# A change to a kernel

A Trainium2 kernel in Tile. Each change is traced through the code before it is run; then its result is given, and at the end why.

## The inputs

From the reference program:

~~~python
D_MODEL = 1024
BATCH = 1
SEQ = 256
DEPTH = 1
D_RNN = 1024
RNN_BLOCKS = 8
RNN_BW = D_RNN // RNN_BLOCKS
CONV_W = 4
LRU_C = 8.0
N_HEADS = 8
HEAD_DIM = 128
D_ATTN = N_HEADS * HEAD_DIM
MOBA_BLOCK = 256
MOBA_TOPK = 3
Q_CHUNK = 32
N_BRANCH = 2
D_FF = 2816
FFN_CONV_W = 3
D_IN = 2 * D_RNN + 3 * D_ATTN + N_BRANCH * D_MODEL
EPS = 1e-6
NEG = -1e30
HEAD_DIM_2 = 64
N_HEADS_NA = 8
N_HEADS_DIL = 8
D_NA = N_HEADS_NA * HEAD_DIM_2
D_DIL = N_HEADS_DIL * HEAD_DIM_2
D_MIX = D_NA + D_DIL
GRID_W = 64
NA_ROWS_MAX = 8
NA_COLS = 16
DIL_CONFIGS = ((128, 1), (512, 4), (2048, 16))
Q_BLOCK = 128
PEER_HEADS = 8
PEER_NKEYS = 128
PEER_N = PEER_NKEYS * PEER_NKEYS
PEER_DKEY = 256
PEER_TOPK = 16
PEER_TOKEN_BLOCK = 128
CTX_LEN = 256
N_MIXERS = 3
HY_ORDER = 2
HY_FILTER_WIDTH = 64
HY_EMB_DIM = 33
HY_INNER_MLPS = 2
HY_DECAY_TARGET = 1e-2
HY_SHORT_DECAY_PCT = 0.3
HY_LONG_DECAY_PCT = 1.5
RW_HEAD_DIM = 64
RW_HEADS = D_MODEL // RW_HEAD_DIM
RW_GN_EPS = 64e-5
FN_GROUPS = 8
def setup_inputs(seed=0):
    out = dict(first_inputs(seed))
    for name, value in second_inputs(seed + 1).items():
        if name != "x":
            out[name + "_2"] = value
    for name, value in third_inputs(seed + 2).items():
        if name != "x":
            out[name + "_3"] = value
    return out
def setup_inputs(seed=0):
    import zlib
    import numpy as np
    out = dict(_drawn_inputs(seed))
    spreads = {}
    factors = {'norm1_g': 3.472,
     'b_r': 8.0,
     'b_i': 8.0,
     'q_norm_g': 5.955,
     'k_norm_g': 6.458,
     'ffn_conv_b': 15.369,
     'norm1_g_2': 3.96,
     'na_rpb_2': 8.59,
     'out_norm_na_g_2': 188.239,
     'out_norm_dil_g_2': 165.548,
     'hy_b_in_3': 3.725,
     'hy_conv_b_3': 3.845,
     'hy_f_freq_3': 8.0,
     'hy_b_out_3': 3.934,
     'norm2_g': 4.511,
     'norm2_g_2': 27.751}
    for name, (base, spread) in spreads.items():
        noise = np.random.default_rng([zlib.crc32(name.encode()), seed]).standard_normal(out[name].shape)
        drawn = base * np.exp(spread * noise) if base else spread * noise
        out[name] = __import__('jax').numpy.asarray(drawn.astype(out[name].dtype))
    for name, factor in factors.items():
        out[name] = (out[name] * factor).astype(out[name].dtype)
    return out
~~~

## The kernel

This version passes the check below. Parts that the changes do not touch are left out, as marked.

~~~python
import math
from contextlib import ExitStack
import ml_dtypes
import numpy as np
import concourse.bass as bass
import concourse.tile as tile
from concourse import mybir
from concourse._compat import with_exitstack
F32 = mybir.dt.float32
F32R = mybir.dt.float32r
BF16 = mybir.dt.bfloat16
I32 = mybir.dt.int32
# ... lines 13 to 31 left out
class K:
    RING = 5
    SPLIT = 3
    def __init__(self, ctx, tc, a):
        self.tc, self.nc, self.a = tc, tc.nc, a
        nc = tc.nc
        self.const = ctx.enter_context(tc.tile_pool(name="const", bufs=1))
        self.dram = ctx.enter_context(tc.tile_pool(name="dram", bufs=1, space=DRAM))
        self.ps = tc.alloc_tile_pool(name="ps", bufs=4, space=PSUM, reuse_waits="tile")
# ... lines 41 to 43 left out
        self.ident = self.const.tile([128, 128], F32, name="ident")
        nc.scalar.dma_start(self.ident, a["ident"])
# ... lines 46 to 62 left out
    def mm(self, name="mm"):
        return self.ps.tile([128, 512], F32, name=name, tag="mm", bufs=self.banks)
    def acc(self, name="ac"):
        return self.ps.tile([128, 512], F32, name=name, tag="ac", bufs=4)
    def start(self, items):
        self.items = items
        self.loaded, self.done = 0, 0
        self.raw, self.parts = {}, []
# ... lines 71 to 78 left out
    def _process(self, wait=False, lower=None):
        nc, i = self.nc, self.done
        self._load(i + 1)
        raw, f = self.raw.pop(i), self.items[i][1]
        self.done += 1
        if f is not None:
            f(raw)
            return
        hi = self.split_p.tile([128, 1024], F32R, name="whi")
        lo = self.split_p.tile([128, 1024], F32R, name="wlo")
        nc.scalar.activation(hi, raw, AF.Copy)
        self.parts.append((hi, lo))
# ... lines 91 to 96 stand in the diff
        if self.consume_first:
            self.settle()
        while self.done < len(self.items) and (not self.parts or self.done < n and len(self.parts) < m):
            self._process()
        self._load(self.done + self.RING)
        self.settle()
        for _ in range(self.bg_rate):
            if self.bg:
                self.bg.pop(0)()
        return self.parts.pop(0)
    def ahead(self, n):
        self.still = False
        while len(self.parts) < n:
            self._process(lower=self.nc.gpsimd if self.parts else None)
    def drain_raw(self):
        while self.done < len(self.items) and self.items[self.done][1] is not None:
            self._process()
    def later(self, f, *args):
        self.post.append(lambda: f(*args))
    def settle(self):
        post, self.post = self.post, []
        for f in post:
            f()
    def flush(self):
        while self.bg:
            self.bg.pop(0)()
    def mm3(self, out, lhs, rhs, start, stop):
        nc = self.nc
        nc.tensor.matmul(out, lhs[0], rhs[0], start=start, stop=False)
        nc.tensor.matmul(out, lhs[0], rhs[1], start=False, stop=False)
        nc.tensor.matmul(out, lhs[1], rhs[0], start=False, stop=stop)
    def cols_of(self, hT, out):
        w = self.get()
        for c in range(8):
            self.mm3(out, [z[:, c * 128:c * 128 + 128] for z in w], [z[:, c] for z in hT], c == 0, c == 7)
    def pair(self, hT):
        p = self.mm().rearrange("p (n t) -> p n t", n=2)
        for nt in range(2):
            self.cols_of(hT, p[:, nt])
        return p
    def rows_part(self, ps, hT, q, n=8):
        w = self.get()
        for t in range(2):
            for j in range(2):
                c = 2 * q + j
                self.mm3(ps[t], [z[:, c, t * 128:t * 128 + 128] for z in hT],
                         [z[:, j * 512:j * 512 + 512] for z in w], c % n == 0, c % n == n - 1)
    def rows_of(self, hT, after=None):
        ps = [self.mm(), self.mm()]
# ... lines 146 to 150 left out
    def rsqrt(self, pool, v, n, name):
        nc = self.nc
        t = pool.tile([128, 2, n], F32, name="rs" + name)
        y, u = t[:, 0], t[:, 1]
        cols = [(v[:, i:i + 1], y[:, i:i + 1], u[:, i:i + 1]) for i in range(n)] if n <= 2 else [(v, y, u)]
        f = -2.0 ** (-13 / 27)
        seed = 0x5F3759DF - 2 ** 31 + math.log2(-f) * 2 ** 23
        for v, y, u in cols:
            nc.vector.tensor_scalar(y.bitcast(I32), v.bitcast(I32), -0.5, float(round(seed)), op0=ALU.mult, op1=ALU.add)
        for _ in range(3):
            for v, y, u in cols:
                if n <= 2:
                    nc.vector.scalar_tensor_tensor(u, y, y, v, op0=ALU.mult, op1=ALU.mult)
                else:
                    nc.vector.tensor_mul(u, y, y)
                    nc.vector.tensor_mul(u, u, v)
            for v, y, u in cols:
                nc.vector.scalar_tensor_tensor(y, u, -3.0 * f * f, y, op0=ALU.add, op1=ALU.mult)
            f = -2 * f ** 3
        return t[:, 0]
    def rms(self, pool, x, name, n=1024, junk=None):
        nc = self.nc
        sv = pool.tile([128, 2, 2], F32, name="ss" + name)
        ss, v = sv[:, 0], sv[:, 1]
        if junk is None:
            junk = pool.tile([128, 1024], F32, name="junk", bufs=1)
        for t in range(2):
            nc.scalar.activation(junk[:, :n], x[:, t], AF.Square, accum_out=ss[:, t:t + 1])
        nc.vector.tensor_scalar(v, ss, 1.0 / n, 1e-6, op0=ALU.mult, op1=ALU.add)
        return self.rsqrt(pool, v, 2, name)
    def square(self, t, h, junk):
        if t == h == 0:
            self.ss = self.const.tile([128, 2, 2], F32, name="ssf")
        self.nc.scalar.activation(junk, self.x[:, t, 512 * h:512 * h + 512], AF.Square,
                                  accum_out=self.ss[:, h, t:t + 1])
    def rms_x(self, pool, name):
        nc = self.nc
        v = pool.tile([128, 2], F32, name="v" + name)
        nc.vector.tensor_add(v, self.ss[:, 0], self.ss[:, 1])
        nc.vector.tensor_scalar(v, v, 1.0 / 1024, 1e-6, op0=ALU.mult, op1=ALU.add)
        return self.rsqrt(pool, v, 2, name)
    def norm_of(self, pool, x, eps, name, st=None):
# ... lines 193 to 203 left out
        return mv, self.rsqrt(pool, v, 2, "l" + name)
    def layer_norm(self, pool, x, xn, eps, name):
        nc = self.nc
        mv, r = self.norm_of(pool, x, eps, name)
        for t in range(2):
            nc.vector.tensor_scalar(xn[:, t], x[:, t], mv[:, t, 0:1], r[:, t:t + 1], op0=ALU.subtract, op1=ALU.mult)
    def parts_of(self, hi, lo, src):
        self.nc.scalar.activation(hi, src, AF.Copy)
        self.nc.vector.tensor_sub(lo, src, hi)
    def keep_warm(self, p, n):
        for _ in range(n):
            self.nc.tensor.transpose(p[:, 0:128], self.ident, self.ident)
    def transposed(self, hT, xn, scale, shift=None, tmp=None, pairs=range(4), warm=0):
        nc = self.nc
        def full(n, c):
            return tmp[n] if isinstance(tmp, list) else tmp[:, c]
        hi, lo = hT
        todo = []
        for c2 in pairs:
            p = self.mm()
            if c2 == pairs[0]:
                self.keep_warm(p, warm)
            for j in range(4):
                c, t = 2 * c2 + j // 2, j % 2
                nc.tensor.transpose(p[:, j * 128:j * 128 + 128], xn[:, t, c * 128:c * 128 + 128], self.ident)
# ... lines 229 to 232 left out
            if shift is None:
                for c, src in cs:
                    if scale is None:
                        nc.scalar.activation(hi[:, c], src, AF.Copy)
                        nc.vector.tensor_sub(lo[:, c], src, hi[:, c])
                    else:
                        nc.scalar.activation(hi[:, c], src, AF.Copy, scale=scale(c))
                        nc.vector.scalar_tensor_tensor(lo[:, c], src, scale(c), hi[:, c], op0=ALU.mult,
                                                       op1=ALU.subtract)
                continue
            for i in range(0, 6, 2):
                for n in (i, i + 1):
                    if n < 4:
                        c, src = cs[n]
                        if n % 2:
                            nc.scalar.activation(full(n, c), src, AF.Identity, scale=scale(c), bias=shift(c))
                        else:
                            nc.vector.tensor_scalar(full(n, c), src, scale(c), shift(c), op0=ALU.mult, op1=ALU.add)
                for n in (i - 2, i - 1):
                    if n >= 0:
                        c = cs[n][0]
                        nc.scalar.activation(hi[:, c], full(n, c), AF.Copy)
                        nc.vector.tensor_sub(lo[:, c], full(n, c), hi[:, c])
    def split_tile(self, pool, shape, name, bufs=None):
        return (pool.tile(shape, F32R, name=name + "h", bufs=bufs), pool.tile(shape, F32R, name=name + "l", bufs=bufs))
    def row(self, pool, src, name, n=1024, **kw):
        t = pool.tile([128, n], F32, name=name, **kw)
        self.nc.scalar.dma_start(t, src.to_broadcast([128, n]))
        return t
    def modulation(self, pool, which, c, w, b):
# ... lines 263 to 266 left out
        def silu():
            nc.scalar.activation(th, c, AF.Tanh, scale=0.5)
# ... lines 269 to 271 left out
        def total(s):
            if s not in state:
                return
            z, o = state.pop(s)
            p = self.mm()
# ... lines 277 to 281 left out
        def use(s, ch):
            def f(raw):
# ... lines 284 to 294 left out
                if ch == 7:
                    self.later(self.later, total, s)
# ... lines 297 to 300 left out
def spread(weights, raw, first=0):
    p, n, m = [], 0, len(weights) - first
    for i, z in enumerate(weights):
        p.append((z, None))
        while i >= first and n < len(raw) * (i - first + 1) // m:
# ... lines 306 to 333 left out
def block1(k, last):
# ... lines 335 to 337 left out
    sm = tc.alloc_tile_pool(name="b1s", bufs=2, reuse_waits="tile")
# ... lines 339 to 342 left out
    def normed(r, xn, g, warm):
        for t in range(2):
            nc.vector.tensor_scalar_mul(xn[:, t], x[:, t], r[:, t:t + 1])
        k.ahead(2)
        hT = k.split_tile(p1, [128, 8, 256], "hT")
        k.transposed(hT, xn, lambda c: k.col(g, c), warm=warm)
        return hT
    xn = tok(big("xn"))
    hT = normed(k.rms(p1, x, "n1", junk=xn[:, 0]), xn, "norm1_g", 26)
# ... lines 352 to 355 left out
    def softplus0():
        nc.scalar.activation(spt[:, 0], lam, AF.Abs)
        nc.scalar.activation(spt[:, 1], spt[:, 0], AF.Exp, scale=-1.0)
# ... lines 359 to 382 left out
    def x_post(r, p):
        u = up[r % 2]
        nc.scalar.activation(u[:, :, 3:259], p, AF.Copy)
# ... lines 386 to 392 left out
        def rest():
            conv(1)
            s = slice(2 * r, 2 * r + 2)
            k.later(k.parts_of, xas[0][:, s], xas[1][:, s], xa[:, s])
        conv(0)
        k.later(rest)
    def rnn_gate(g, r, w):
        s = slice(2 * r, 2 * r + 2)
        p = k.mm().rearrange("p (n t) -> p n t", n=2)
# ... lines 402 to 419 left out
    def qk_norm(raw, T, rows):
        ss = sm.tile([128, 16], F32, name="qss")
# ... lines 422 to 432 left out
        def scale(t):
# ... lines 434 to 442 left out
    def qk_transpose(raw, T, g):
        for h2 in range(4):
# ... lines 445 to 448 left out
            nc.scalar.activation(T[:, 2 * h2:2 * h2 + 2], p.rearrange("p (h t) -> p h t", h=2), AF.Copy,
                                 scale=k.col(g))
# ... lines 451 to 469 left out
    for s in range(2):
# ... lines 471 to 486 left out
        k.later(qk_norm, raw, T, None if s else rq)
    qT, kT = Ts
    yas = k.split_tile(p1, [128, 8, 256], "yR")
    def ya_post(r, p):
        s = slice(2 * r, 2 * r + 2)
        ge = sm.tile([128, 2, 256], F32, name="th")
        nc.scalar.activation(ge, p, AF.Gelu_apprx_tanh)
        k.later(ya_mul, s, ge)
    def ya_mul(s, ge):
        nc.vector.tensor_mul(om[:, s], om[:, s], ge)
        k.later(k.parts_of, yas[0][:, s], yas[1][:, s], om[:, s])
    for r in range(4):
        k.later(ya_post, r, k.pair(hT))
# ... lines 500 to 509 left out
    def softmax(h, p):
# ... lines 511 to 520 left out
        for t, (u0, u1) in enumerate(spans):
            nc.scalar.activation(s[:, u0:u1], s[:, u0:u1], AF.Exp, bias=nm[:, t:t + 1], accum_out=z[:, t:t + 1])
# ... lines 523 to 526 left out
    def weigh(s):
        pt = k.acc()
        for j in range(3):
            nc.tensor.transpose(pt[:, j * 128:j * 128 + 128], s[:, j * 128:j * 128 + 128], k.ident)
        sT = sm.tile([128, 384], F32, name="at_T")
        nc.scalar.activation(sT, pt[:, :384], AF.Copy)
        return sT
    def values(h, sT):
        py = k.acc()
        nc.tensor.matmul(py[:, 0:256], v[:, 0, h * 128:h * 128 + 128], sT[:, 0:256], start=True, stop=False)
        nc.tensor.matmul(py[:, 128:256], v[:, 1, h * 128:h * 128 + 128], sT[:, 256:384], start=False, stop=True)
        k.later(k.parts_of, ybs[0][:, h], ybs[1][:, h], py[:, :256])
    gates = [big("gate0"), big("gate1")]
    def gate_post(r, p):
        nc.scalar.activation(gates[r // 4][:, 2 * (r % 4):2 * (r % 4) + 2], p, AF.Tanh, scale=0.5)
    prob = {}
    for r in range(8):
        p = k.mm().rearrange("p (n t) -> p n t", n=2)
# ... lines 545 to 547 left out
        ps = scores(r)
# ... lines 549 to 552 left out
        k.later(gate_post, r, p)
    mgs = k.split_tile(p1, [128, 8, 256], "hT")
    def merge(s, r, p):
# ... lines 556 to 558 left out
        else:
            nc.vector.scalar_tensor_tensor(g, g, 1.0, p, op0=ALU.add, op1=ALU.mult)
            nc.vector.tensor_add(g0, g0, g)
            u = slice(2 * r, 2 * r + 2)
            k.later(k.parts_of, mgs[0][:, u], mgs[1][:, u], g0)
    for s, y in ((0, yas), (1, ybs)):
        for r in range(4):
            p = k.pair(y)
# ... lines 567 to 570 left out
            k.later(merge, s, r, p)
    junk = up[0][:, :, 3:259]
    def x_add(r, ps, f):
        for t in range(2):
            xs = x[:, t, r * 512:r * 512 + 512]
            nc.vector.scalar_tensor_tensor(xs, ps[t], f, xs, op0=ALU.mult, op1=ALU.add)
            k.square(t, r, junk)
    k.settle()
    k.settle()
    for r in range(2):
        ps = [k.mm(), k.mm()]
# ... lines 582 to 584 left out
        k.later(x_add, r, ps, 0.5)
    k.settle()
    sm.release()
    pa.release()
    pb = tc.alloc_tile_pool(name="b1b", bufs=2, reuse_waits="tile")
    xn = pb.tile([128, 2, 1024], F32, name="xn", bufs=1)
    hT = normed(k.rms_x(p1, "n2"), xn, "norm2_g", 35)
    accs = [k.acc() for _ in range(4)]
    def down(r):
        act = acts[r]
        for j in range(2):
            wd = k.get()
            for t in range(2):
                for n in range(2):
                    k.mm3(accs[2 * t + n], [z[:, j, t * 128:t * 128 + 128] for z in act],
                          [z[:, n * 512:n * 512 + 512] for z in wd], r == 0 and j == 0, r == 10 and j == 1)
    def up_post(r, p, cv):
        u = up[r % 2]
        nc.scalar.activation(u[:, :, 3:259], p, AF.Copy)
# ... lines 604 to 610 left out
        k.later(nc.scalar.activation, cv, cv, AF.Gelu_apprx_tanh)
    def gate_mul(r, p, cv):
        nc.vector.tensor_mul(cv, cv, p)
        acts[r] = k.split_tile(pb, [128, 2, 256], "act")
        k.later(k.parts_of, acts[r][0], acts[r][1], cv)
    acts = {}
    for r in range(11):
        cv = pb.tile([128, 2, 256], F32, name="cv")
        k.later(up_post, r, k.pair(hT), cv)
        k.later(gate_mul, r, k.pair(hT), cv)
        if r:
            down(r - 1)
    k.settle()
    k.settle()
# ... lines 625 to 627 left out
    for t in range(2):
        for n in range(2):
            xs = x[:, t, n * 512:n * 512 + 512]
            nc.vector.tensor_add(xs, accs[2 * t + n], xs)
# ... lines 632 to 642 left out
class Columns:
    def __init__(self, k, mod, pool):
        self.k, self.mod = k, mod
        self.mc = pool.tile([128, 48], F32, name="mc")
        self.sc = pool.tile([128, 2, 8], F32, name="mod_sc")
# ... lines 648 to 650 left out
    def scales(self, i, g):
        self.k.nc.vector.scalar_tensor_tensor(self.sc[:, i], self.mc[:, 24 * i + 8:24 * i + 16], 1.0,
# ... lines 653 to 655 left out
    def scale(self, i):
        return lambda c: self.sc[:, i, c:c + 1]
def block2(k, mod, M):
# ... lines 659 to 662 left out
    sm = tc.alloc_tile_pool(name="b2s", bufs=2, reuse_waits="tile")
    M.scales(0, "norm1_g2")
    g1 = k.row(p1, mod[2:3], "g1")
    hT = k.split_tile(p1, [128, 8, 256], "hT2")
    on = p1.tile([128, 2, 1024], F32, name="on")
    r = k.rms_x(sm, "m1")
# ... lines 669 to 671 left out
    k.transposed(hT, on, M.scale(0), M.shift(0), tmp=[sm.tile([128, 256], F32, name="tr_full", bufs=4) for _ in range(4)], warm=35)
# ... lines 673 to 678 left out
    def copy_qk(g, s, r, p):
        nc.scalar.activation(qk[g][s][:, 2 * r:2 * r + 2], p, AF.Copy)
    def copy_v(g, ps):
        for t in range(2):
            nc.scalar.activation(vs[g][:, t], ps[t], AF.Copy)
    biases = {}
    def load_bias(n):
        biases[n] = sm.tile([128, 512], F32, name="bias", bufs=3)
# ... lines 687 to 689 left out
    def scores(n):
# ... lines 691 to 693 left out
        p = k.mm()
# ... lines 695 to 700 left out
    def softmax(n):
        p, bias = st.pop(n), biases.pop(n)
        s = sm.tile([128, 512], F32, name="s2", bufs=3)
        nc.vector.scalar_tensor_tensor(s, p, 0.125, bias, op0=ALU.mult, op1=ALU.add)
        m = sm.tile([128, 2], F32, name="m2")
        nc.vector.reduce_max(m, s.rearrange("p (t k) -> p t k", t=2), axis=AX.X)
        nc.vector.tensor_scalar_mul(m, m, -1.0)
        for t in range(2):
            nc.scalar.activation(s[:, t * 256:t * 256 + 256], s[:, t * 256:t * 256 + 256], AF.Exp,
                                 bias=m[:, t:t + 1], accum_out=zs[:, t, n:n + 1])
        st[n] = s
    def weigh(n):
        s = st.pop(n)
        pt = k.mm()
        for kt in range(2):
            for t in range(2):
                nc.tensor.transpose(pt[:, kt * 256 + t * 128:kt * 256 + t * 128 + 128],
                                    s[:, t * 256 + kt * 128:t * 256 + kt * 128 + 128], k.ident)
        sT = sm.tile([128, 2, 256], F32, name="sT2")
        nc.scalar.activation(sT, pt.rearrange("p (k t) -> p k t", k=2), AF.Copy)
        st[n] = sT
    def values(n):
# ... lines 723 to 725 left out
        sT = st.pop(n)
# ... lines 727 to 730 left out
        if h % 4 == 3:
            k.later(normalise, g, h // 4, st.pop("o"))
    def normalise(g, i, o):
# ... lines 734 to 737 left out
        if i == 0:
            st["ss"] = sm.tile([128, 3, 2], F32, name="sso")
        ss = st["ss"]
        def squares():
            for t in range(2):
                nc.scalar.activation(junk[:, 0:256], y[:, t], AF.Square, accum_out=ss[:, i, t:t + 1])
            if i:
                k.later(root)
        def root():
            nc.vector.tensor_add(ss[:, 2], ss[:, 0], ss[:, 1])
            nc.vector.tensor_scalar(ss[:, 2], ss[:, 2], 1.0 / 512, 1e-6, op0=ALU.mult, op1=ALU.add)
            rg.append(k.rsqrt(sm, ss[:, 2], 2, f"o{g}"))
        k.later(squares)
# ... lines 751 to 761 left out
    for s in range(2):
        for r in range(2):
            k.later(copy_qk, 0, s, r, k.pair(hT))
    k.later(copy_v, 0, k.rows_of(hT))
    n = 0
    k.consume_first = True
    for s in range(2):
        for r in range(2):
            p = k.mm().rearrange("p (n t) -> p n t", n=2)
# ... lines 771 to 774 left out
            k.later(copy_qk, 1, s, r, p)
    def beside(q):
        if q < 3:
            step(8 + q)
        k.still = q == 2
    copy_v(1, k.rows_of(hT, beside))
    yT = k.split_tile(p1, [128, 8, 256], "hT2")
    def x_add(g, r, ps):
        for t in range(2):
            y = sm.tile([128, 512], F32, name="s2", bufs=3)
# ... lines 785 to 791 stand in the diff
        return k.col("og2", c)
    scores(11)
    weigh(9)
    softmax(11)
    k.settle()
    k.transposed(yT, on, og, pairs=(0, 1))
    values(8)
    step(12)
    k.settle()
    p0 = [k.acc(), k.acc()]
# ... lines 802 to 808 left out
    k.transposed(yT, on, og, pairs=(2,))
    p1_ = [k.mm(), k.mm()]
# ... lines 811 to 813 left out
    step(18)
    p2 = [k.acc(), k.acc()]
    k.rows_part(p2, yT, 2, 4)
    k.settle()
    x_add(0, 1, p1_)
    k.transposed(yT, on, og, pairs=(3,))
    p3 = [k.mm(), k.mm()]
    k.rows_part(p3, yT, 2, 4)
    M.vectors(1)
    k.still = True
# ... lines 824 to 830 stand in the diff
    k.settle()
    sm.release()
    p1.release()
    fnet.release()
    return M.scale(1), M.shift(1)
def peer(k, mod, pA, normed_at):
    nc, tc, a, x = k.nc, k.tc, k.a, k.x
    tk = tc.alloc_tile_pool(name="tk", bufs=1, reuse_waits="tile")
    pu = tc.alloc_tile_pool(name="pu", bufs=1, reuse_waits="tile")
    k.ps.release()
    ps = tc.alloc_tile_pool(name="psp", bufs=1, space=PSUM, reuse_waits="tile")
    k.ps = tc.alloc_tile_pool(name="psw", bufs=1, space=PSUM, reuse_waits="tile")
    iota16 = tk.tile([128, 16], F32, name="iota16")
# ... lines 844 to 846 left out
    hT = k.split_tile(pu, [128, 8, 256], "hT3")
    E0, G0 = quarter("early0", 0), quarter("G0", 0)
    early, G1 = quarter("early", 1), quarter("G1", 1)
    xn = E0[:, 0:2048].rearrange("p (t d) -> p t d", t=2)
    sc = [early[:, 2048 * t:2048 + 2048 * t].rearrange("p (n i) -> p n i", n=16) for t in range(2)]
    hfull = early[:, 4096:6144].rearrange("p (c t) -> p c t", c=8)
    q3 = early[:, 6144:6656].rearrange("p (n t) -> p n t", n=2)
    subk = early[:, 6656:6912]
    eq = early[:, 6912:7424].rearrange("p (s e r) -> p s e r", s=2, e=16)
    cand = early[:, 7424:7680]
    def small(i, n=32, dtype=F32):
        return early[:, 7680 + i:7680 + i + n].bitcast(dtype) if dtype != F32 else early[:, 7680 + i:7680 + i + n]
    def halves(z):
        return z.rearrange("p (s e) -> p s e", s=2)
    topv, topi = [small(64 * i) for i in range(2)], [small(64 * i + 32, 32, U32) for i in range(2)]
# ... lines 862 to 923 stand in the diff
        nc.vector.max_index(out=i[:, 8 * n:8 * n + 8], in_max=v[:, 8 * n:8 * n + 8], in_values=src)
        if n == 0:
            without(v, src)
    def without(v, src):
        nc.vector.match_replace(out=src, in_to_replace=v[:, 0:8], in_values=src, imm_value=-3.0e38)
    def quick():
        tv, ti, bv, bi = (z[0] for z in (topv, topi, bestv, besti))
        for i in range(2):
            src, u = sc[0][:, i], slice(16 * i, 16 * i + 8)
            nc.vector.max(out=tv[:, u], in_=src)
            nc.vector.max_index(out=ti[:, u], in_max=tv[:, u], in_values=src)
# ... lines 935 to 941 left out
        for i in range(2):
            u = slice(16 * i, 16 * i + 8)
# ... lines 944 to 949 left out
        ids8 = tk.tile([128, 8], I32, name="ids8")
# ... lines 951 to 953 left out
    def choose(s):
# ... lines 955 to 962 left out
        def gate():
            st["g"] = tk.tile([128, 16], F32, name="gate", bufs=16)
            st["z"] = tk.tile([128, 2], F32, name="gz", bufs=2)
            nc.scalar.activation(st["z"][:, 0:1], bv[:, 0:1], AF.Copy, scale=-1.0)
            nc.scalar.activation(st["g"], bv, AF.Exp, bias=st["z"][:, 0:1], accum_out=st["z"][:, 1:2])
# ... lines 968 to 979 left out
        def rows():
            z = tk.tile([128, 16], I32, name="ids", bufs=16)
            nc.vector.scalar_tensor_tensor(z, sel[:, 0:16], 128.0, sel[:, 16:32], op0=ALU.mult, op1=ALU.add)
            ids[s] = ids.get(s, []) + [z[:, e:e + 1] for e in range(len(ids.get(s, [])), 16)]
        def norm():
            nc.vector.reciprocal(st["z"][:, 1:2], st["z"][:, 1:2])
            nc.scalar.activation(st["g"], st["g"], AF.Copy, scale=st["z"][:, 1:2])
            gates[s] = st["g"]
        def half(i, n):
            top8(tv[:, 16 * i:16 * i + 16], ti[:, 16 * i:16 * i + 16], sc[t][:, 2 * h + i], n)
        z = [lambda i=i, n=n: half(i, n) for i in range(2) for n in range(2)]
        if s == 0:
            z[0::2] = [lambda i=i: without(tv[:, 16 * i:16 * i + 8], sc[0][:, i]) for i in range(2)]
# ... lines 993 to 995 left out
    def pump(n):
        while n:
            if not work:
                z = "main" if heads["main"] <= min(heads["ready"], 7) else "other"
                if z == "other" and heads[z] > min(8 + heads["ready"], 15):
                    return
                work.extend(choose(heads[z]))
                heads[z] += 1
            work.pop(0)()
            n -= 1
    N = 256
    places, rows, use = [], {}, {}
    def add_places(owner, tiles):
        use[owner] = 0
        places.extend((owner, z) for z in tiles)
# ... lines 1011 to 1018 left out
    def refill():
        while places and st["n"] < N and st["n"] % 16 < len(ids.get(st["n"] // 16, ())):
            owner, z = places.pop(0)
            if owner in closed:
                continue
            n = st["n"]
            z = z() if callable(z) else z
            rows[n] = owner, z
            use[owner] += 1
            i = ids[n // 16][n % 16]
            nc.gpsimd.indirect_dma_start(out=z, out_offset=None, in_=a["uv"],
                                         in_offset=bass.IndirectOffsetOnAxis(ap=i, axis=0))
            st["n"] += 1
    def release(n):
        owner, z = rows.pop(n)
# ... lines 1034 to 1038 left out
    def tokens(t):
        h2[0] = ps.tile([128, 1024], F32, name="h2")
        for c in range(8):
            nc.tensor.transpose(h2[0][:, c * 128:c * 128 + 128], hfull[:, c, t * 128:t * 128 + 128], k.ident)
    dots = {}
    def dot(n):
        s, e = n // 16, n % 16
        if e == 0:
            dots[s] = [tk.tile([128, 16], F32, name=f"dots{i}", bufs=2) for i in range(3)]
# ... lines 1048 to 1052 left out
    def weight(n):
# ... lines 1054 to 1056 left out
        nc.scalar.activation(w, g, AF.Copy, scale=gates[s][:, e:e + 1])
        diags[n] = tk.tile([128, 128], F32, name="diag", bufs=4)
        nc.scalar.activation(diags[n], k.ident, AF.Copy, scale=w)
    def add(n):
        d = diags.pop(n)
# ... lines 1062 to 1067 left out
    def finish(t):
        for j in range(2):
            u = slice(512 * j, 512 * j + 512)
            y = ys[t][:, u]
            nc.vector.tensor_mul(y, y, F.g2[:, u])
            nc.vector.tensor_add(x[:, t, u], x[:, t, u], y)
            k.square(t, j, k.mm())
    def ahead(n):
        if n == 128:
            tokens(1)
        if n < N:
            dot(n)
            weight(n)
    def choice(n):
# ... lines 1082 to 1102 stand in the diff
            for i in range(2):
                k.still = r == 7
                k.cols_of(hT, p[:, i])
                if i:
                    k.later(half_scores, r, p)
                yield
    pl = pr = None
    def weights_done():
        nonlocal pl, pr
        assert not k.parts and not k.raw
        pu.release()
        k.split_p.release()
        pl = tc.alloc_tile_pool(name="gl", bufs=2, reuse_waits="tile")
        pr = tc.alloc_tile_pool(name="gs", bufs=3, side="right", reuse_waits="tile")
        for owner, pool, n in (("L", pl, 2), ("S", pr, 3)):
            again[owner] = lambda owner=owner, pool=pool: pool.tile([128, 2048], F32, name="rows" + owner)
            add_places(owner, [again[owner]] * n)
        add_places("R", [k.ring[:, 2048 * i:2048 * i + 2048] for i in range(2)])
        closed.update(("E0", "G0", "G1"))
        k.ps.release()
        k.banks = 2
# ... lines 1124 to 1142 stand in the diff
                        weights_done()
                        refill()
        if F is None and pr is not None and use["E0"] == use["G0"] == use["G1"] == 0:
            F = Spectra(k, quarter)
            F.second()
            nc.scalar.dma_start(F.g2, mod[5:6].to_broadcast([128, 1024]))
            steps = F.steps(0) + F.steps(1)
            add_places("K1", [F.tiles[1][:, 6144:8192]])
        if F is not None and n % 7 in (0, 2, 4):
            k.settle()
            if steps:
                steps.pop(0)()
# ... lines 1155 to 1161 left out
        if st["n"] >= 232:
            closed.add("K1")
            if use["K1"] == 0 and not steps and not loaded:
                loaded.append(n)
                k.settle()
# ... lines 1167 to 1169 left out
        if loaded and n == loaded[0] + 4:
            F.norm(tk, 0)
# ... lines 1172 to 1174 left out
    k.settle()
    finish(1)
    k.settle()
# ... lines 1178 to 1180 left out
    tk.release()
    k.banks = 4
    k.ps = tc.alloc_tile_pool(name="ps2", bufs=4, space=PSUM, reuse_waits="tile")
# ... lines 1184 to 1221 left out
class Spectra:
    def __init__(self, k, quarter):
        self.k, self.quarter = k, quarter
        self.R = quarter("KR", 0, F32R)
        self.tiles = [quarter("K0", 0)]
# ... lines 1227 to 1233 left out
    def spectra(self, o):
        return self.tiles[o][:, 0:5120].rearrange("p (c q n) -> p c q n", c=4, q=5)
    def second(self):
        self.tiles.append(self.quarter("K1", 1))
        self.K.append(self.spectra(1))
        self.inv_steps += self.constant(self.inv, self.k.a["inv"], self.tiles[1][:, 5120:6144])
    def constant(self, parts, src, raw):
        nc = self.k.nc
        nc.scalar.dma_start(raw, src)
        r = raw.rearrange("p (t c) -> p t c", t=parts[0].shape[1])
        n = parts[0].shape[1]
        return [lambda i=i: self.k.parts_of(parts[0][:, i], parts[1][:, i], r[:, i]) for i in range(n)]
    def steps(self, o):
        k, N = self.k, 256
        nc, a = k.nc, k.a
        work = self.tiles[0][:, 5120:8192]
        h = work[:, 0:1024].rearrange("p (r t c) -> p r t c", r=2, t=2)
        ab = work[:, 1024:2048].rearrange("p (q c) -> p q c", q=4)
        fw, win, bias = work[:, 2048:2304], work[:, 2304:2816].rearrange("p (t c) -> p t c", t=2), work[0:1, 2816:3072]
        sd = ab[:, 2:4]
        def load(o, ch):
            cs = slice(ch * N, ch * N + N)
            nc.scalar.dma_start(fw, a["f_w3"][:, o * 1024 + ch * N:o * 1024 + ch * N + N])
            nc.scalar.dma_start(win, a["window"].rearrange("(t p) d -> p t d", p=128)[:, :, cs])
        def load_bias(o, ch):
            nc.scalar.dma_start(bias, a["f_bias"][o:o + 1, ch * N:ch * N + N])
# ... lines 1260 to 1264 left out
        def taps(o, ch):
            for dr in range(2):
                p = k.mm().rearrange("p (t c) -> p t c", t=2)
# ... lines 1268 to 1271 left out
                k.later(nc.vector.tensor_mul, h[:, dr], p, win)
            k.later(nc.vector.memset, h[0:1, 1, 0, :], 0.0)
        def sums(o, ch):
# ... lines 1275 to 1277 left out
            k.later(added)
# ... lines 1279 to 1283 left out
        def total(o, ch):
            p = k.mm()
# ... lines 1286 to 1289 left out
            k.later(totals, o, ch, p)
        def totals(o, ch, p):
            for i in range(2):
                nc.vector.reciprocal(self.rc[:, o, 2 * ch + i:2 * ch + i + 1], p[:, N + 2 * i:N + 2 * i + 1])
            nc.vector.tensor_mul(bias, bias, p[0:1, :N])
            nc.vector.tensor_add(sd[0:1, 0], sd[0:1, 0], bias)
            if (o, ch) == (1, 3):
                self.gate_columns()
        def parts(o, ch):
            for s, z in enumerate((sd, h[:, 0])):
                q = split(o, ch, s)
                nc.scalar.activation(q[0], z, AF.Copy)
                k.later(nc.vector.tensor_sub, q[1], z, q[0])
            for z in following(o, ch):
                load_bias(*z)
        def spectrum(o, ch, s):
            q = split(o, ch, s)
            for rows, ms in ([(0, (0, 4)), (2, (1,))], [(3, (5, 3))])[s]:
                p = k.mm()[:, :N * len(ms)].rearrange("p (m c) -> p m c", m=len(ms))
                for i, m in enumerate(ms):
                    for t in range(2):
                        k.mm3(p[:, i], [z[:, t, m * 128:m * 128 + 128] for z in self.dft], [z[:, t] for z in q],
                              t == 0, t == 1)
                k.later(nc.scalar.activation, self.K[o][:, ch, rows:rows + len(ms)], p, AF.Copy)
# ... lines 1314 to 1321 left out
        for ch in range(4):
            if (o, ch) == (1, 2):
                r += [lambda: self.inv_steps.pop(0)() for _ in range(4)]
            z = [step(f, o, ch) for f in (taps, sums, total, parts)]
# ... lines 1326 to 1339 left out
    def loads(self):
        k = self.k
        nc, a = k.nc, k.a
        K0, K1 = self.tiles
        self.xn = K0[:, 5120:7168].rearrange("p (t d) -> p t d", t=2)
# ... lines 1345 to 1348 left out
    def norm(self, pool, t):
        k, nc, x, xn = self.k, self.k.nc, self.k.x, self.xn
# ... lines 1351 to 1353 left out
        nc.vector.tensor_add(v, k.ss[:, 0, t:t + 1], k.ss[:, 1, t:t + 1])
        nc.vector.tensor_scalar(v, v, 1.0 / 1024, 1e-6, op0=ALU.mult, op1=ALU.add)
        r = k.rsqrt(pool, v, 1, f"f{t}")
# ... lines 1357 to 1359 left out
        nc.scalar.activation(xn[:, t], x[:, t], AF.Square, bias=nm, accum_out=sq)
        nc.vector.tensor_scalar(sq, sq, 1.0 / 1024, 1e-6, op0=ALU.mult, op1=ALU.add)
        r = k.rsqrt(pool, sq, 1, f"l{t}")
        nc.vector.tensor_scalar(xn[:, t], x[:, t], nm, r[:, 0:1], op0=ALU.add, op1=ALU.mult)
    def last(self):
        Z = self.Z = self.quarter("Z", 1, F32R)
        self.hT = [Z[:, 2048 * i:2048 * i + 2048].rearrange("p (c t) -> p c t", c=8) for i in range(2)]
        self.zs = [Z[:, 4096 + 2048 * i:6144 + 2048 * i].rearrange("p (t c) -> p t c", t=2) for i in range(2)]
def block3(k, mod, F, out):
    nc, tc, a, x = k.nc, k.tc, k.a, k.x
    K, dft, inv = F.K, F.dft, F.inv
    K0, K1 = F.tiles
    rp = tc.alloc_tile_pool(name="rows", bufs=1, reuse_waits="tile")
    pz = tc.alloc_tile_pool(name="pz", bufs=1, reuse_waits="tile")
# ... lines 1374 to 1376 left out
    for n, shape, src in (("tcol", [128, 18], a["tcol"]), ("mask", [16, 16], a["ident"][0:16, 0:16]),
                          ("sum16", [128, 16], a["sum16"])):
        px[n] = rp.tile(shape, F32, name="px_" + n)
        nc.sync.dma_start(px[n], src)
# ... lines 1381 to 1389 left out
    xn, pos = F.xn, F.pos
# ... lines 1391 to 1393 left out
    k.settle()
    F.last()
    hT, zs = F.hT, F.zs
    tmp = [pos[:, 0, 256 * i:256 * i + 256] for i in range(4)]
    k.transposed(hT, xn, lambda c: mc[:, 8 + c:9 + c], lambda c: mc[:, c:c + 1], tmp=tmp, warm=25)
    up = [K0[:, 7168:7684].rearrange("p (n t) -> p n t", n=2), rp.tile([128, 2, 258], F32, name="hup")]
    cvb = [K1[:, 7168 + 512 * i:7680 + 512 * i].rearrange("p (n t) -> p n t", n=2) for i in range(2)]
    ts = [[pz.tile([128, 2, 256], F32, name=f"ts{i}{j}") for j in range(2)] for i in range(2)]
    x1, x2 = pos, xn
# ... lines 1403 to 1408 left out
    def conv_post(r, p):
        i = PAIRS3.index(r) % 2
        u, cv = up[i], cvb[i]
        for i in range(2):
            n = 2 * r + i
            nc.scalar.activation(u[:, i, 1:257], p[:, i], AF.Identity, bias=k.col("hb", n))
# ... lines 1415 to 1420 left out
    def to_rows(r):
        cv = cvs.pop(r)
        p = k.acc()
        for t in range(2):
            for i in range(2):
                o = t * 256 + i * 128
                nc.tensor.transpose(p[:, o:o + 128], cv[:, i, t * 128:t * 128 + 128], k.ident)
        p = p.rearrange("p (t c) -> p t c", t=2)
        u = slice(256 * (r % 4), 256 * (r % 4) + 256)
        if r < 4:
            k.parts_of(zs[0][:, :, u], zs[1][:, :, u], p)
        else:
            nc.scalar.activation((x1 if r < 8 else x2)[:, :, u], p, AF.Copy)
    def forward(o, c):
        u = slice(c * 256, c * 256 + 256)
        for m in range(2):
            p = k.acc(f"F{o}{c}{m}").rearrange("p (q c) -> p q c", q=2)
            for i in range(2):
                for t in range(2):
                    b = (m + 2 * i) * 128
                    k.mm3(p[:, i], [z[:, t, b:b + 128] for z in dft], [z[:, t, u] for z in zs], t == 0, t == 1)
            kr = K[o][:, c, 0:2] if m == 0 else K[o][:, c, 2:3].to_broadcast([128, 2, 256])
            t1, t2 = ts[m]
# ... lines 1444 to 1469 left out
    m2, bo = K0[:, 0:1024], K0[:, 1024:2048]
# ... lines 1471 to 1534 left out
    after = {}
# ... lines 1536 to 1579 left out
class ExpertWeights:
# ... lines 1581 to 1592 left out
        self.slots = [[(t, i, 2048 // len(p)) for t, i in p] for p in pieces]
        self.tiles = {}
# ... lines 1595 to 1608 left out
    def fetch(self, upto):
        while self.n < min(upto, len(self.srcs)):
            src, slot = self.srcs[self.n], self.slot(self.n)
# ... lines 1612 to 1616 left out
        slot = self.slot(i)
        return [t[:, 512 * j:512 * j + 512] for t in slot for j in range(4 // len(slot))]
def experts(k, mod, tiles, mc, st, px, out):
# ... lines 1620 to 1623 left out
    tiles.room["extra"] = lambda: pe.tile([128, 1024], F32, name="extra")
# ... lines 1625 to 1653 left out
        nc.scalar.activation(z, p, AF.Identity, scale=g, bias=b)
# ... lines 1655 to 1694 left out
    aT, src = aT[:16], p[:16, :256]
    gv = pe.tile([16, 32], F32, name="gv")
    gi = pe.tile([16, 32], U32, name="gi")
    for r in range(4):
# ... lines 1699 to 1701 left out
        if r < 3:
            nc.vector.match_replace(out=aT, in_to_replace=gv[:, s], in_values=src, imm_value=-1.0)
            src = aT
# ... lines 1705 to 1730 left out
    ps = [k.mm() for _ in range(3)]
# ... lines 1732 to 1788 left out
            slot = pe.tile([128, 2, 16], F32, name="slot")
# ... lines 1790 to 1989 left out
def model_kernel(ctx: ExitStack, tc: tile.TileContext, a: dict, out: bass.AP):
# ... lines 1991 to 1997 left out
    M = Columns(k, mod2, pc)
    block1(k, lambda: M.vectors(0))
    pA = [tc.alloc_tile_pool(name="pA0", bufs=2, reuse_waits="tile")]
    normed_at = block2(k, mod2, M)
    pA.append(tc.alloc_tile_pool(name="pA1", bufs=2, reuse_waits="tile"))
    F = peer(k, mod2, pA, normed_at)
# ... lines 2004 to 2026 left out
~~~

## The check

Each version is built for the chip and then run in the instruction-level simulator with its race detector on. The run must end, and the outputs must be finite and agree with the reference within bounds. A version can fail by a data race, a semaphore race, a deadlock, NaN or inf, wrong values, a read of memory that it has not written, or a refusal by the build. The simulator fills memory that was never written with NaN and refuses most reads of bytes that still belong to an earlier tile. Tile gives a tile its slot at its first write; tiles of one tag take their slots in the order in which the code first writes them, while other ready work may be reordered; a deadlock over slots is found when the kernel is built.

## Change 1, to the kernel above

~~~diff
--- before.py
+++ after.py
@@ -91,6 +91,10 @@
         if wait:
             return lambda: nc.vector.tensor_sub(lo, raw, hi)
         (lower or nc.vector).tensor_sub(lo, raw, hi)
+    def uppers(self, n):
+        self.lowers = [self._process(wait=True) for _ in range(n)]
+    def lower(self):
+        self.lowers.pop(0)()
     def get(self):
         n = self.loaded
         m = 1 if self.still else self.SPLIT
@@ -785,7 +789,7 @@
             nc.vector.scalar_tensor_tensor(y, ps[t], rg[g][:, t:t + 1], g1[:, r * 512:r * 512 + 512], op0=ALU.mult,
                                            op1=ALU.mult)
             xs = x[:, t, r * 512:r * 512 + 512]
-            (nc.vector if g and not t else nc.gpsimd).tensor_add(xs, xs, y)
+            (nc.vector if g and t else nc.gpsimd).tensor_add(xs, xs, y)
             if g:
                 k.square(t, r, junk)
     def og(c):
@@ -824,7 +828,6 @@
     k.rows_part(p2, yT, 3, 4)
     k.later(x_add, 1, 0, p2)
     k.rows_part(p3, yT, 3, 4)
-    k._process()
     k.later(x_add, 1, 1, p3)
     k.consume_first = False
     M.scales(1, "norm2_g2")
@@ -862,62 +865,55 @@
     bestv, besti = [small(128 + 32 * i, 16) for i in range(2)], [small(144 + 32 * i, 16, U32) for i in range(2)]
     topf, ji, jf, sel = small(192), small(224, 32, U32), small(256), small(288)
     nc.scalar.dma_start(subk, a["subk"])
-    v2 = tk.tile([128, 2], F32, name="vm2")
-    def norm_rows(t):
-        v = v2[:, t:t + 1]
-        nc.vector.tensor_add(v, k.ss[:, 0, t:t + 1], k.ss[:, 1, t:t + 1])
-        nc.vector.tensor_scalar(v, v, 1.0 / 1024, 1e-6, op0=ALU.mult, op1=ALU.add)
-        nc.vector.tensor_scalar_mul(xn[:, t], x[:, t], k.rsqrt(tk, v, 1, f"m2{t}"))
-    def transposed_rows(t, warm=0):
-        u = slice(t * 128, t * 128 + 128)
-        ps = [k.mm() for _ in range(2)]
-        k.keep_warm(ps[0], warm)
-        for c in range(8):
-            nc.tensor.transpose(ps[c // 4][:, c % 4 * 128:c % 4 * 128 + 128], xn[:, t, c * 128:c * 128 + 128], k.ident)
-        def lower(q):
-            c4 = slice(4 * q, 4 * q + 4)
-            nc.vector.tensor_sub(hT[1][:, c4, u], hfull[:, c4, u], hT[0][:, c4, u])
-        for q in range(2):
-            for j in range(4):
-                c, src = 4 * q + j, ps[q][:, j * 128:j * 128 + 128]
-                if j % 2:
-                    nc.scalar.activation(hfull[:, c, u], src, AF.Identity, scale=normed_at[0](c), bias=normed_at[1](c))
-                else:
-                    nc.vector.tensor_scalar(hfull[:, c, u], src, normed_at[0](c), normed_at[1](c), op0=ALU.mult,
-                                            op1=ALU.add)
-            nc.scalar.activation(hT[0][:, 4 * q:4 * q + 4, u], hfull[:, 4 * q:4 * q + 4, u], AF.Copy)
-            if q:
-                lower(0)
-        lower(1)
-    def cols_of_rows(w, t, out):
-        for c in range(8):
-            k.mm3(out, [z[:, c * 128:c * 128 + 128] for z in w], [z[:, c, t * 128:t * 128 + 128] for z in hT], c == 0,
-                  c == 7)
+    k.uppers(2)
+    r = k.rms_x(tk, "m2")
+    for t in range(2):
+        nc.vector.tensor_scalar_mul(xn[:, t], x[:, t], r[:, t:t + 1])
+    ps4 = [k.mm() for _ in range(4)]
+    k.keep_warm(ps4[0], 40)
+    for c in range(8):
+        for t in range(2):
+            o = c % 2 * 256 + t * 128
+            nc.tensor.transpose(ps4[c // 2][:, o:o + 128], xn[:, t, c * 128:c * 128 + 128], k.ident)
+    def full(c, on_dve):
+        src, sc, sh = ps4[c // 2][:, c % 2 * 256:c % 2 * 256 + 256], normed_at[0](c), normed_at[1](c)
+        if on_dve:
+            nc.vector.tensor_scalar(hfull[:, c], src, sc, sh, op0=ALU.mult, op1=ALU.add)
+        else:
+            nc.scalar.activation(hfull[:, c], src, AF.Identity, scale=sc, bias=sh)
+    def upper(c):
+        nc.scalar.activation(hT[0][:, c:c + 2], hfull[:, c:c + 2], AF.Copy)
+    def lower(c):
+        nc.vector.tensor_sub(hT[1][:, c:c + 2], hfull[:, c:c + 2], hT[0][:, c:c + 2])
+    full(0, True)
+    full(1, False)
+    upper(0)
+    full(2, True)
+    k.lower()
+    full(3, False)
+    lower(0)
+    upper(2)
+    full(4, True)
+    full(5, False)
+    lower(2)
+    upper(4)
+    full(6, False)
+    full(7, True)
+    lower(4)
+    upper(6)
+    lower(6)
+    k.lower()
     def half_scores(r, p):
         nc.scalar.activation(q3, p, AF.Copy)
         k.later(half_products, r)
-    def half_products(r, ts=(0, 1)):
+    def half_products(r):
         q, ps = q3, k.mm()
         for n in range(2):
-            for t in ts:
+            for t in range(2):
                 nc.tensor.matmul(ps[:, t * 256 + n * 128:t * 256 + n * 128 + 128], q[:, n, t * 128:t * 128 + 128],
                                  subk[:, n * 128:n * 128 + 128], start=True, stop=True)
-        for t in ts:
+        for t in range(2):
             nc.scalar.activation(sc[t][:, 2 * r:2 * r + 2], ps[:, t * 256:t * 256 + 256], AF.Copy)
-    def first_scores(t):
-        u = slice(t * 128, t * 128 + 128)
-        p = k.mm()[:, 0:256].rearrange("p (n t) -> p n t", n=2)
-        for i in range(2):
-            cols_of_rows(first[i], t, p[:, i])
-        nc.scalar.activation(q3[:, :, u], p, AF.Copy)
-        half_products(0, (t,))
-    norm_rows(0)
-    transposed_rows(0, warm=44)
-    k._process()
-    norm_rows(1)
-    first = [k.parts.pop(0) for _ in range(2)]
-    first_scores(0)
-    transposed_rows(1)
     ids, gates = {}, {}
     def top8(v, i, src, n):
         nc.vector.max(out=v[:, 8 * n:8 * n + 8], in_=src)
@@ -1082,21 +1078,22 @@
         ahead(n + 2)
         add(n)
         if n == 132:
+            k.settle()
             finish(0)
         refill()
+    k.later(half_scores, 0, k.pair(hT))
+    k.settle()
+    k.settle()
     quick()
     refill()
     tokens(0)
-    first_scores(1)
-    pump(13)
-    refill()
     for r in (1, 2):
         k.later(half_scores, r, k.pair(hT))
     k.settle()
+    pump(13)
+    refill()
     k.settle()
     heads["ready"] = 2
-    pump(13)
-    refill()
     def rest():
         for r in range(3, 8):
             p = k.mm().rearrange("p (n t) -> p n t", n=2)
@@ -1124,19 +1121,20 @@
         k.ps = tc.alloc_tile_pool(name="psf", bufs=1, space=PSUM, reuse_waits="tile")
     F, steps, loaded, stream = None, [], [], False
     tiles = rest()
+    next(tiles)
     ahead(0)
     ahead(1)
     for n in range(N):
         choice(n)
         if pr is None or n % 4 != 3:
-            pump(1)
+            pump(2 if n < 7 else 1)
         refill()
         if tiles is not None:
-            if n % 7 == 1 and n < 70:
+            if n % 7 == 1 and n < 60:
                 next(tiles)
-            elif n % 7 in (3, 5) and n > 7:
+            elif n % 7 in (3, 5):
                 k.settle()
-                if n % 14 == 12:
+                if n % 14 == 5:
                     heads["ready"] = 3 + n // 14
                     if heads["ready"] == 7:
                         tiles = None
~~~

### Trace

1. Hunks in order.
 - `uppers`/`lower`: new methods holding deferred `tensor_sub(lo, raw, hi)` closures (tags `whi`, `wlo`, raw weight ring).
 - `x_add`: for g = 1, GpSimd now adds half t=0 and VectorE half t=1.
 - Block end: one `k._process()` is removed.
 - `peer` head: per-half norm, transposes and `first_scores` become one 256-token pass. `ps4` holds four `mm` tiles, with `rms_x(tk, "m2")`, `full`/`upper`/`lower` and a `half_products` without `ts`.
 - `choice`: `k.settle()` before `finish(0)` at n = 132.
 - Start of selection: head 0 goes through `k.pair`, and there is one `pump(13)` instead of two.
 - Main loop: one `next(tiles)` before it, a pump of 2 for n < 7, limit 60, and `ready` steps at n%14 == 5.

2. Count of split weights. `k.still = True` precedes the last two `rows_part` calls. At most `SPLIT` = 3 parts exist and each `get` pops one, so at most 2 remain on entry. With m = 1 a non-empty list is not refilled, so the two gets leave 0. Before, `_process` twice made 2 parts, popped by `first`. Now `uppers(2)` makes 2, and `k.pair(hT)` for head 0 does two gets, 2 to 1 to 0. Same weights, same order.

3. Could a raw weight be overwritten before its deferred subtraction? `_process` calls only `_load(i + 1)`; the further prefetch `_load(self.done + self.RING)` sits in `get`. Between `k.uppers(2)` and the second `k.lower()` stand `rms_x`, transposes, `full`, `upper` and `lower`, with no `get`. Both subtractions are thus traced before any later load, and before the pair's matmuls read `lo`. The closures capture per-call `lo, raw, hi`. A callback item would return None, but the old code needed two real parts at this point as well. Suspicion closed by the absence of a `get` in that stretch.

4. `x_add`: `xs` and `y` are both SBUF tiles, legal for GpSimd, which the Trainium skill bars only from PSUM. `k.square` then reads x on ScalarE; Tile orders that cross-engine read. Sums land in `ss[:, h, t]` for h = 0, 1. The last `x_add(1, 1, p3)` runs at the block's `k.settle()`, before `rms_x` adds `ss[:, 0]` and `ss[:, 1]`, so all four cells are written.

5. Norm and transposes. `r` is [128,2]; `xn[:, t]` is scaled for t = 0, 1. Channel c lands in `ps4[c // 2]` at offset c%2·256 + t·128: c=0 gives 0 and 128 in bank 0, c=3 gives 256 and 384 in bank 1, c=7 gives 256 and 384 in bank 3. `full(c)` reads exactly those 256 columns. Warm transposes into `ps4[0][:, 0:128]` are overwritten by c=0, t=0; each transpose is a single write, so nothing is summed onto stale data.

6. Must four `mm` banks be free at once? `self.banks` inside `peer` is left out. If it were two, `ps4[2]` would wait for `full(0)` and `full(1)`, which need earlier transposes, the x statistics and the scale and shift columns. No cycle arises either way.

7. Coverage: `full` runs for 0,1,2,3,4,5,6,7; `upper` at 0,2,4,6, each after both its channels; `lower` at 0,2,4,6, each after its `upper`. All of `hT` and `hfull` is written before `k.pair` and `tokens(0)`. The local name `sc` in `full` shadows the score list only inside that function.

8. Head 0 scores: `k.later(half_scores, 0, ...)`, the first settle copies p to `q3` and queues the products, and the second runs `half_products(0)` for both halves. Then `quick()` reads `sc[0][:, 0:2]`: written. Any spill of `pump(13)` into head 8 reads `sc[1]` head 0: also written.

9. Heads 1 and 2: head 2's first get runs `half_scores(1)` and its second runs `half_products(1)` before `q3` is rewritten. Settle then writes `q3` for head 2; `pump(13)` works apart from `q3`, in head 0's scores in `sc[0]`, `cand`, `eq`, the small regions and tiles of `tk`; the next settle runs the head 2 products before `ready` = 2.

10. Generator: heads 3 to 7 need 10 steps. One comes before the loop, then n = 1, 8, 15, 22, 29, 36, 43, 50, 57: nine, total 10. Head 3 ends at n=1; settle at 3 copies, settle at 5 multiplies, `ready` = 3 + 0 = 3. Head 4 ends at 15; 17, 19; 3 + 1 = 4. Head 5: 29; 31, 33; 5. Head 6: 43; 45, 47; 6. Head 7: 57; 59, 61; 7. `pump` never sees a head before its scores.

11. `weights_done()` now comes at n = 61. Total gets: 2 + 4 + 10 = 16. As many weights are popped as before, so the assertion on `k.parts` and `k.raw` meets the same empty lists as before, and the settle at 61 has read the last PSUM tile.

12. Does one `pump(13)` before `ahead(0)` suffice for `gates[0]`? The length of `choose` partly lies in left-out lines. Printed pieces are 4 half steps plus `gate`, `rows`, `norm` and hidden steps for candidates and index selection; 13 for one head is consistent with the two old calls of 13, but not proven. With 13, head 0 finishes before the loop. Head 1 then needs 13 more, and 14 are pumped by n = 6, while `dot(16)` falls in `choice(14)`. From there a pump per trip gives 16 per 16 tokens against 13. Ample, with a residual doubt if a head takes more than 13; that would raise a missing key while building.

13. The settle at n = 132 (132%7 = 6) runs posts queued at n = 130. Anything they queue runs at 133 before the next step, only earlier than before, and it empties PSUM tiles before `finish(0)` takes junk ones. No consumer precedes its producer.

14. Space: `tk` trades three tiny statistics tiles for two; no material growth.

15. Weighing: the riskiest new access is the deferred `lo = raw - hi`, closed by the lack of any `get` before the second `k.lower()`. The pacing in step 12 is the only open doubt. The forecast is a pass.

Verdict before the run: it passes the check (chance of passing: 84 in 100).

### Result

The version passed the check.

## Why change 1 passed

A near version deadlocked:

~~~text
DeadlockException: Deadlock detected!
Tile mm_9123 (needed by I-9125, InstActivation from kernel.py::188) is waiting for a slot of tag 'mm' (without tag= or offset=, a tile's tag is its name) of pool 'psf' (bufs=2); all of that tag's slots are held by mm_9083, mm_9096.
Tile rowsS_9162 (needed by I-9165, InstDMACopy from kernel.py::1025) is waiting for a slot of tag 'rowsS' (without tag= or offset=, a tile's tag is its name) of pool 'gs' (bufs=3); all of that tag's slots are held by rowsS_9009, rowsS_9130, rowsS_9142.
If the tiles on a line above must be live at the same time, raise bufs= for their tag or give some of them another tag.
  line 2020, in kernel: with tile.TileContext(nc) as tc:
~~~

From that version to this one:

~~~diff
--- before.py
+++ after.py
@@ -1079,4 +1079,5 @@
         add(n)
         if n == 132:
+            k.settle()
             finish(0)
         refill()
~~~

The tight place is `finish(0)` at `n == 132`. Each of its two passes calls `k.square(t, j, k.mm())`, so each takes an `mm` tile. After `weights_done`, `k.banks = 2` leaves two slots in pool `psf`.

Spectrum work also takes `mm` tiles and queues their readers with `k.later`. It runs at `n % 7 in (0, 2, 4)`: 130 % 7 = 4, and the next turn is 133. Readers queued at 130 are therefore still untraced at 132.

Without the added `k.settle()`, the near version's message has `mm_9123`, needed by the activation I-9125, waiting while `mm_9083` and `mm_9096` hold both slots. The message does not name the holders' users. Likely they are the two tiles of `spectrum(o, ch, 0)`: the first takes 2·2·3 = 12 matmuls, which fits the step of 13 between the ids. Their readers, `k.later(nc.scalar.activation, ...)`, would then be traced after the waiting activation, on the same engine. The waiting `rowsS_9162` is likely a consequence.

With `k.settle()` first, those readers are traced before `finish(0)` asks for a slot. The rule, that a tile waits until a slot of its tag is released, comes from the message; the count of two comes from the code. The kernel before the change had no such settle. It retired the heads at n = 68, now 61, so likely another step preceded 132.

On a chip. No chip run of this version is shown, and a pass in the simulator leaves that open.

The trace in hindsight. The forecast was right. Step 13 decided it: the settle "empties PSUM tiles before `finish(0)` takes junk ones". It stopped short of the two-slot count and of the deadlock that the line prevents, and step 15 named the deferred `lo` subtraction as riskiest instead.

Step 12 is false: "a pump per trip gives 16 per 16 tokens". Once `pr` is set at n = 61, `n % 4 != 3` leaves 12 per 16. At 13 per head there are 13 + 14 + 55 = 82 pumps through n = 61 and 214 before `choice(238)`, against 208 needed: a margin of 6, not "Ample".

Step 6 rested on left-out `self.banks`; its "No cycle arises either way" is unproven and not run. The pass settles the pacing doubt for this build only.

To carry over. When a change shifts the pacing of work that queues PSUM readers with `later`, count the `mm` tiles still awaiting untraced readers wherever other code takes one, against the slots of that phase.
